# A change to a kernel

A Trainium2 kernel in Tile. Each change is traced through the code before it is run; then its result is given, and at the end why.

## The reference

~~~python
import math
import jax, jax.numpy as jnp
from jax import lax
import numpy as np
D_MODEL = 1024
BATCH = 1
SEQ = 512
DEPTH = 1
CHUNK = 64
LEFT_CHUNKS = 8
BAND = LEFT_CHUNKS + 1
N_HEADS = 16
HEAD_DIM = 64
D_ATTN = N_HEADS * HEAD_DIM
MAX_REL = 128
D_RNN = D_MODEL
N_RG_BLOCKS = 16
RG_BLOCK = D_RNN // N_RG_BLOCKS
CONV_W = 4
RG_C = 8.0
D_FF = ((8 * D_MODEL // 3 + 255) // 256) * 256
IN_COLS = 3 * D_ATTN + 2 * D_RNN + 2 * D_MODEL
EPS = 1e-6
NEG_INF = -1e30
kernel_name = "hybrid_chunked_attn_rglru_gated_block"
def rmsnorm(x, g):
    xf = x.astype(jnp.float32)
    var = jnp.mean(xf * xf, axis=-1, keepdims=True)
    return (xf * lax.rsqrt(var + EPS) * g.astype(jnp.float32)).astype(x.dtype)
def rel_bias_band(table):
    i = jnp.arange(CHUNK)[:, None]
    m = jnp.arange(BAND * CHUNK)[None, :]
    dist = i - m + LEFT_CHUNKS * CHUNK
    idx = jnp.clip(dist, -MAX_REL, MAX_REL) + MAX_REL
    return table[:, idx]
def chunked_band_attention(q, k, v, rel_table):
    B, S, _ = q.shape
    nc = S // CHUNK
    q = q.reshape(B, nc, CHUNK, N_HEADS, HEAD_DIM)
    k = k.reshape(B, nc, CHUNK, N_HEADS, HEAD_DIM)
    v = v.reshape(B, nc, CHUNK, N_HEADS, HEAD_DIM)
    pad = jnp.zeros((B, LEFT_CHUNKS, CHUNK, N_HEADS, HEAD_DIM), k.dtype)
    kp = jnp.concatenate([pad, k], axis=1)
    vp = jnp.concatenate([pad, v], axis=1)
    kb = jnp.concatenate([kp[:, j:j + nc] for j in range(BAND)], axis=2)
    vb = jnp.concatenate([vp[:, j:j + nc] for j in range(BAND)], axis=2)
    scale = 1.0 / math.sqrt(HEAD_DIM)
    s = jnp.einsum('bnqhd,bnkhd->bhnqk', q, kb).astype(jnp.float32) * scale
    s = s + rel_bias_band(rel_table).astype(jnp.float32)[None, :, None, :, :]
    key_chunk = jnp.arange(nc)[:, None] - LEFT_CHUNKS + (jnp.arange(BAND * CHUNK)[None, :] // CHUNK)
    valid = key_chunk >= 0
    s = jnp.where(valid[None, None, :, None, :], s, NEG_INF)
    p = jax.nn.softmax(s, axis=-1).astype(v.dtype)
    o = jnp.einsum('bhnqk,bnkhd->bnqhd', p, vb)
    return o.reshape(B, S, D_ATTN)
def causal_depthwise_conv(x, w, b):
    S = x.shape[1]
    xp = jnp.pad(x, ((0, 0), (CONV_W - 1, 0), (0, 0)))
    y = sum(xp[:, j:j + S] * w[j] for j in range(CONV_W))
    return y + b
def rg_lru(x, w_r, b_r, w_i, b_i, lam):
    B, S, D = x.shape
    xb = x.reshape(B, S, N_RG_BLOCKS, RG_BLOCK)
    r = jax.nn.sigmoid(jnp.einsum('bsnd,nde->bsne', xb, w_r).reshape(B, S, D) + b_r)
    i = jax.nn.sigmoid(jnp.einsum('bsnd,nde->bsne', xb, w_i).reshape(B, S, D) + b_i)
    log_a = -RG_C * r.astype(jnp.float32) * jax.nn.softplus(-lam.astype(jnp.float32))
    a = jnp.exp(log_a)
    mult = jnp.sqrt(-jnp.expm1(2.0 * log_a))
    bx = mult * (i * x).astype(jnp.float32)
    def combine(left, right):
        a1, b1 = left
        a2, b2 = right
        return a1 * a2, a2 * b1 + b2
    _, h = lax.associative_scan(combine, (a, bx), axis=1)
    return h.astype(x.dtype)
def setup_inputs(seed: int = 0) -> dict:
    key = jax.random.key(seed)
    ks = jax.random.split(key, 20)
    L = DEPTH
    def nrm(k, shape, fan_in):
        return jax.random.normal(k, shape, jnp.float32) * (fan_in ** -0.5)
    x = jax.random.normal(ks[0], (BATCH, SEQ, D_MODEL), jnp.float32)
    norm_mix_g = 1.0 + 0.05 * jax.random.normal(ks[1], (L, D_MODEL), jnp.float32)
    w_in = nrm(ks[2], (L, D_MODEL, IN_COLS), D_MODEL)
    b_merge = 0.01 * jax.random.normal(ks[3], (L, 2 * D_MODEL), jnp.float32)
    rel_table = 0.5 * jax.random.normal(ks[4], (L, N_HEADS, 2 * MAX_REL + 1), jnp.float32)
    w_attn_out = nrm(ks[5], (L, D_ATTN, D_MODEL), D_ATTN)
    conv_w = nrm(ks[6], (L, CONV_W, D_RNN), CONV_W)
    conv_b = 0.01 * jax.random.normal(ks[7], (L, D_RNN), jnp.float32)
    w_rg_r = nrm(ks[8], (L, N_RG_BLOCKS, RG_BLOCK, RG_BLOCK), RG_BLOCK)
    b_rg_r = 0.01 * jax.random.normal(ks[9], (L, D_RNN), jnp.float32)
    w_rg_i = nrm(ks[10], (L, N_RG_BLOCKS, RG_BLOCK, RG_BLOCK), RG_BLOCK)
    b_rg_i = 0.01 * jax.random.normal(ks[11], (L, D_RNN), jnp.float32)
    u = jax.random.uniform(ks[12], (L, D_RNN), jnp.float32, 0.9, 0.999)
    a0 = u ** (1.0 / RG_C)
    rg_lambda = jnp.log(a0) - jnp.log1p(-a0)
    w_rnn_out = nrm(ks[13], (L, D_RNN, D_MODEL), D_RNN)
    w_o = nrm(ks[14], (L, D_MODEL, D_MODEL), D_MODEL)
    norm_ffn_g = 1.0 + 0.05 * jax.random.normal(ks[15], (L, D_MODEL), jnp.float32)
    w_ffn_in = nrm(ks[16], (L, D_MODEL, 2 * D_FF), D_MODEL)
    w_ffn_out = nrm(ks[17], (L, D_FF, D_MODEL), D_FF)
    final_norm_g = 1.0 + 0.05 * jax.random.normal(ks[18], (D_MODEL,), jnp.float32)
    return {"x": x, "norm_mix_g": norm_mix_g, "w_in": w_in, "b_merge": b_merge,
            "rel_table": rel_table, "w_attn_out": w_attn_out, "conv_w": conv_w,
            "conv_b": conv_b, "w_rg_r": w_rg_r, "b_rg_r": b_rg_r, "w_rg_i": w_rg_i,
            "b_rg_i": b_rg_i, "rg_lambda": rg_lambda, "w_rnn_out": w_rnn_out, "w_o": w_o,
            "norm_ffn_g": norm_ffn_g, "w_ffn_in": w_ffn_in, "w_ffn_out": w_ffn_out,
            "final_norm_g": final_norm_g}
def reference(x, norm_mix_g, w_in, b_merge, rel_table, w_attn_out, conv_w, conv_b,
              w_rg_r, b_rg_r, w_rg_i, b_rg_i, rg_lambda, w_rnn_out, w_o,
              norm_ffn_g, w_ffn_in, w_ffn_out, final_norm_g):
    h = x
    splits = [D_ATTN, 2 * D_ATTN, 3 * D_ATTN, 3 * D_ATTN + D_RNN,
              3 * D_ATTN + 2 * D_RNN, 3 * D_ATTN + 2 * D_RNN + D_MODEL]
    for l in range(DEPTH):
        xn = rmsnorm(h, norm_mix_g[l])
        u = jnp.einsum('bsd,de->bse', xn, w_in[l])
        q, k, v, xr, gr, ga, gb = jnp.split(u, splits, axis=-1)
        ya = chunked_band_attention(q, k, v, rel_table[l]) @ w_attn_out[l]
        xc = causal_depthwise_conv(xr, conv_w[l], conv_b[l])
        hr = rg_lru(xc, w_rg_r[l], b_rg_r[l], w_rg_i[l], b_rg_i[l], rg_lambda[l])
        yb = (hr * jax.nn.gelu(gr)) @ w_rnn_out[l]
        gates = jax.nn.sigmoid(jnp.concatenate([ga, gb], axis=-1) + b_merge[l])
        g_a, g_b = jnp.split(gates, 2, axis=-1)
        h = h + (g_a * ya + g_b * yb) @ w_o[l]
        hn = rmsnorm(h, norm_ffn_g[l])
        gu = hn @ w_ffn_in[l]
        g, up = jnp.split(gu, 2, axis=-1)
        h = h + (jax.nn.silu(g) * up) @ w_ffn_out[l]
    return rmsnorm(h, final_norm_g)
_drawn_inputs = setup_inputs
def setup_inputs(seed=0):
    import zlib
    import numpy as np
    out = dict(_drawn_inputs(seed))
    spreads = {}
    factors = {'norm_mix_g': 2.9,
     'b_merge': 25.827,
     'conv_b': 3.199,
     'b_rg_r': 38.212,
     'b_rg_i': 34.542,
     'norm_ffn_g': 4.39}
    for name, (base, spread) in spreads.items():
        noise = np.random.default_rng([zlib.crc32(name.encode()), seed]).standard_normal(out[name].shape)
        drawn = base * np.exp(spread * noise) if base else spread * noise
        out[name] = __import__('jax').numpy.asarray(drawn.astype(out[name].dtype))
    for name, factor in factors.items():
        out[name] = (out[name] * factor).astype(out[name].dtype)
    return out
~~~

## The kernel

This version passes the check below. Parts that the changes do not touch are left out, as marked.

~~~python
from contextlib import ExitStack
import concourse.bass as bass
import concourse.tile as tile
from concourse import mybir
from concourse._compat import with_exitstack
from concourse.masks import make_identity
F32 = mybir.dt.float32
F32R = mybir.dt.float32r
AF = mybir.ActivationFunctionType
ALU = mybir.AluOpType
PSUM = bass.MemoryType.PSUM
P = 128
D = 1024
S = 512
KT = D // P
NT = S // P
HEADS = 16
HD = 64
DFF = 2816
FT = DFF // P
MAXREL = 128
EPS = 1e-6
NEG = -1e30
GELU_C = 0.7978845608028654
GELU_A = 0.044715
C_Q, C_K, C_V, C_XR, C_GR, C_GA, C_GB = (i * D for i in range(7))
V_CW, V_CB, V_BR, V_BI, V_LAM, V_BM, V_GF = 0, 32, 40, 48, 56, 64, 80
NV = 88
CW = 256
@with_exitstack
def block_kernel(ctx: ExitStack, tc: tile.TileContext, x, norm_mix_g, w_in, b_merge, rel_table,
# ... lines 32 to 35 left out
    def pool_of(name, bufs=1, side="left"):
        return tc.tile_pool(name=name, bufs=bufs, side=side, reuse_waits="tile")
    def opened(name, bufs=1, side="left"):
        st = ExitStack()
        return st, st.enter_context(pool_of(name, bufs, side))
    cp = ctx.enter_context(pool_of("cp"))
    wp = ctx.enter_context(pool_of("wp", 2))
    tg_ = ctx.enter_context(pool_of("tg", 2))
    xn_stack, xnp = opened("xnT")
    nm_stack, nm = opened("norm")
    rnn_stack, rnp = opened("rnn", 1, "right")
    qk_stack, qkp = opened("qk", 3, "right")
    rw_stack, rw = opened("rw", 2, "right")
    rw2_stack, rw2 = opened("rw2", 2, "right")
    ps = ctx.enter_context(tc.tile_pool(name="ps", bufs=2, space=PSUM))
    dr = ctx.enter_context(tc.tile_pool(name="dr", bufs=1, space=bass.MemoryType.DRAM))
    def f(ap):
        return ap.bitcast(F32)
    def mm_tile(name, tag="mm"):
        return ps.tile([P, S], F32, tag=tag, bufs=4 if tag == "mm" else 2, name=name)
    def mm3(o, sh, sl, mh, ml, start, stop):
        pe.matmul(o, sh, mh, start=start, stop=False)
        pe.matmul(o, sh, ml, start=False, stop=False)
        pe.matmul(o, sl, mh, start=False, stop=stop)
    def split(hi, lo, src):
        act.activation(hi, src, AF.Copy)
        dve.tensor_sub(lo, src, f(hi))
    def split_pair(o, src):
        split(o[:, 0], o[:, 1], src)
    def cols(src, col, width=CW):
        return (src, col, width)
    chunks = []
    index = {}
    strassen = [f"gb{j}" for j in range(2, KT, 2)] + [f"yb{j}" for j in range(0, KT, 2)]
    strassen += [f"f{w}{j}" for j in range(2, FT, 2) for w in "gu"]
    def plan(name, *parts, rows=0, kts=KT):
        index[name] = len(chunks)
        chunks.append((name, parts, rows, kts))
    for j in range(0, KT, 2):
        plan(f"xr{j}", cols(w_in, C_XR + j * P))
        plan(f"gr{j}", cols(w_in, C_GR + j * P))
    def plan_qk(pr):
        plan(f"qk{pr}", cols(w_in, C_Q + pr * P, P), cols(w_in, C_K + pr * P, P))
    def plan_v(gr):
        plan(f"v{gr}", cols(w_in, C_V + gr * CW))
    plan_qk(0)
    for j in range(0, KT, 2):
        plan(f"gb{j}", cols(w_in, C_GB + j * P))
    for j in range(0, KT, 2):
        plan(f"yb{j}", cols(w_rnn_out, j * P))
    plan_v(0)
    for pr in range(1, HEADS // 2):
        plan_qk(pr)
        if pr in (2, 4, 6):
            plan_v(pr // 2)
    for j in range(0, KT, 2):
        plan(f"ga{j}", cols(w_in, C_GA + j * P))
    for j in range(0, KT, 2):
        plan(f"ya{j}", cols(w_attn_out, j * P))
    for cc in (0, 2, 3, 1):
        plan(f"wo{cc}", cols(w_o, cc * CW))
    for j in range(0, FT, 2):
        plan(f"fg{j}", cols(w_ffn_in, j * P))
        plan(f"fu{j}", cols(w_ffn_in, DFF + j * P))
    for cc in range(4):
        for k0 in range(0, FT, KT):
            plan(f"fo{cc}_{k0}", cols(w_ffn_out, cc * CW), rows=k0 * P, kts=min(KT, FT - k0))
    made = []
    whole = slice(0, CW)
    raws = {}
    extra = {}
    def load(name, k):
        _, parts, rows, kts = chunks[index[name]]
        n = min(4, kts - k)
        at = rows + k * P
        pl, bufs = wp, 3
        if name in strassen and name[0] == "f":
            loads[0] += 1
            pl, bufs = (room[0], 1) if loads[0] % 4 == 0 else (wp, 3)
        raw = pl.tile([P, n, CW], F32, tag="raw", bufs=bufs, name=f"raw_{name}_{k}")
        to = 0
        for src, col, width in parts:
            sp.dma_start(out=raw[:, :, to:to + width],
                         in_=src[at:at + n * P, col:col + width].rearrange("(k p) e -> p k e", p=P))
            to += width
        raws[name, k] = raw
# ... lines 122 to 124 left out
    def weight_sums(name):
# ... lines 126 to 128 left out
        r0, r1 = raws.pop((name, 0)), raws.pop((name, 4))
        a11, a21, a12, a22 = r0[:, :, 0:P], r0[:, :, P:CW], r1[:, :, 0:P], r1[:, :, P:CW]
        sc = room[0]
        s21, s34 = (pl.tile([P, 2, 4, P], F32, tag=tag, bufs=1, name=f"{tag}_{name}")
                    for pl, tag in ((tp if name[1] == "b" else sc, "s21"), (sc, "s34")))
        s2, s1, s3, s4 = s21[:, 0], s21[:, 1], s34[:, 0], s34[:, 1]
        dve.tensor_add(s1, a21, a22)
        dve.tensor_sub(s2, s1, a11)
        other = pool if name in ("fg2", "fu2", "fg4") else dve
        other.tensor_sub(s3, a11, a21)
        other.tensor_sub(s4, a12, s2)
        blocks_ = {}
        for group in ((("a11", a11), ("a12", a12)), (("s2", s2), ("s1", s1)), (("s3", s3), ("s4", s4)), (("a22", a22),)):
            pl, tag, bufs = sc, "a22", 1 if name[1] == "b" else 2
            if len(group) == 2:
                slots[0] += name[0] == "f"
                pl, tag, bufs = (sc, "whl", 1) if name[0] == "f" and slots[0] % 5 == 0 else (wp, "whl", 4)
            o = pl.tile([P, len(group), 2, 4, P], F32R, tag=tag, bufs=bufs, name=f"whl_{name}_{group[0][0]}")
            together = group[0][0] in ("s2", "s3") and name != "fg2"
            if together:
                split(o[:, :, 0], o[:, :, 1], (s21 if group[0][0] == "s2" else s34)[:])
            for i, (key, src) in enumerate(group):
                if not together:
                    split(o[:, i, 0], o[:, i, 1], src)
                blocks_[key] = o[:, i]
        return blocks_
    def prefetch(n):
        while len(made) < min(n, len(chunks), index.get(barrier[0], len(chunks))):
            name, parts, rows, kts = chunks[len(made)]
            if name in strassen:
                made.append(weight_sums(name))
                continue
            tiles = []
            for k in range(0, kts, 4):
                n_ = min(4, kts - k)
                if name in extra:
                    hl = extra[name].tile([P, 2, n_, CW], F32R, tag="whl", bufs=4, name=f"whl_{name}_{k}")
                else:
                    hl = wp.tile([P, 2, n_, CW], F32R, tag="whl", bufs=4, name=f"whl_{name}_{k}")
                if (name, k) not in raws:
                    load(name, k)
                raw = raws.pop((name, k))
                if len(made) == 0 and k:
                    act.activation(hl[:, 0], raw[:], AF.Copy)
                    pool.tensor_sub(hl[:, 1], raw[:], f(hl[:, 0]))
                else:
                    split(hl[:, 0], hl[:, 1], raw[:])
                tiles.append(hl)
            made.append(lambda part, k, at, tiles=tiles: tiles[k // 4][:, part, k % 4, at])
    def weights(name, ahead=1):
        prefetch(index[name] + 1 + ahead)
        return made[index[name]]
    def project(o, whl, c, xs, lo=0, hi=S):
        n = len(xs)
        for k in range(n):
            at = slice(c * P, (c + 1) * P)
            mm3(o[:, lo:hi], whl(0, k, at), whl(1, k, at),
                xs[k][:, 0, lo:hi], xs[k][:, 1, lo:hi], k == 0, k == n - 1)
    def block_sums(eng, blk, t, done):
        for i, kh, half, less in ((0, 0, 1, (0, 0)), (1, 1, 1, 0), (3, 1, 0, 1), (2, 1, 1, (0, 1))):
            def terms():
                yield eng.tensor_sub, blk(kh, half, 0), None if less in (0, 1) else blk(*less, 0)
                yield eng.tensor_add, None, blk(kh, half, 1)
                if less not in (0, 1):
                    yield eng.tensor_sub, None, blk(*less, 1)
            for op, one, two in terms():
                n = len(one or two)
                for m in range(n):
                    at = slice(4 // n * m, 4 // n * (m + 1))
                    o = t[i][:, at]
                    op(o, f(one[m]) if one else o, f(two[m]) if two else t[less][:, at])
                    yield
            done(i)
            yield
    def right_side(blk_at, sums):
        out = {f"b{kh + 1}{half + 1}": lambda part, k, kh=kh, half=half: blk_at(kh, half, part, k)
               for kh in range(2) for half in range(2)}
        out.update({f"t{i + 1}": lambda part, k, i=i: sums[i][:, part, k] for i in range(4)})
        return out
    def product(o, w, b, start):
        for k in range(4):
            for i, (wi, bi) in enumerate(((0, 0), (0, 1), (1, 0))):
                pe.matmul(o, w[:, wi, k], b(bi, k), start=start and k == 0 and i == 0,
                          stop=k == 3 and i == 2, skip_group_check=True)
    def block_product(name, i, right, c):
        w = weights(name)
        p = ps.tile([P, 256], F32, tag="mm", bufs=4, name=f"p_{name}")
        q = ps.tile([P, 2, 256], F32, tag="st"[i % 2], bufs=2, name=f"q_{name}")
        a, b = (tg_.tile([P, 2, 256], F32, tag="tg", name=f"keep{n}_{name}") for n in "ab")
        def keep(o, src):
            act.activation(o, src, AF.Copy)
        product(p[:], w["a11"], right["b11"], True)
        keep(a[:, 0], p[:])
        product(q[:, 0], w["a12"], right["b21"], True)
        product(p[:], w["s2"], right["t2"], False)
        keep(a[:, 1], p[:])
        product(q[:, 1], w["s1"], right["t1"], True)
        keep(b[:, 0], q[:, 1])
        product(p[:], w["s3"], right["t3"], False)
        keep(b[:, 1], p[:])
        product(q[:, 1], w["s4"], right["b22"], False)
        dve.tensor_add(c[:, 3], b[:, 0], b[:, 1])
        dve.tensor_add(c[:, 0:2], q[:], a[:])
        product(p[:], w["a22"], right["t4"], False)
        keep(c[:, 2], p[:])
    xt = [nm.tile([P, D], F32, name=f"x{t}") for t in range(NT)]
    for t in range(2):
        sp.dma_start(out=xt[t][:], in_=x[t * P:(t + 1) * P, :])
    idle = tg_.tile([P, S], mybir.dt.bfloat16, tag="tg", name="idle")
    dve.memset(idle[:], 0.0)
    busy = ps.tile([P, S], F32, tag="mm", bufs=4, name="busy")
    for _ in range(16):
        pe.matmul(busy[:], idle[:, 0:P], idle[:], start=True, stop=True)
    gm_r = nm.tile([8, P], F32, name="gm_r")
    act.dma_start(out=gm_r[:], in_=norm_mix_g.rearrange("(t p) -> t p", p=P))
    ident = cp.tile([P, P], F32, name="ident")
    make_identity(nc, ident[:])
    eps_t = cp.tile([P, 1], F32, name="eps_t")
    dve.memset(eps_t[:], EPS)
    warm = cp.tile([P, 1], F32, name="warm")
# ... lines 249 to 255 left out
    for name, w in (("r", w_rg_r), ("i", w_rg_i)):
        raw = nm.tile([P, 8, P], F32, name=f"wrg_raw_{name}")
# ... lines 258 to 262 left out
    vr = nm.tile([NV, P], F32, name="vr")
    sp.dma_start(out=vr[V_CW:V_CW + 32, :], in_=conv_w.rearrange("w (t p) -> (w t) p", p=P))
    for at, vec, n in ((V_CB, conv_b, 8), (V_BR, b_rg_r, 8), (V_BI, b_rg_i, 8), (V_LAM, rg_lambda, 8), (V_BM, b_merge, 16),
                       (V_GF, norm_ffn_g, 8)):
        sp.dma_start(out=vr[at:at + n, :], in_=vec.rearrange("(t p) -> t p", p=P))
    tab = nm.tile([HEADS, 2 * MAXREL + 1], F32, name="tab")
    act.dma_start(out=tab[:], in_=rel_table)
    def rstd(ssq, name):
        sd = cp.tile([P, 1], F32, tag="sd", bufs=4, name=f"sd_{name}")
        act.activation(sd[:], ssq, AF.Sqrt, bias=eps_t[:], scale=1.0 / D)
        rs = cp.tile([P, 1], F32, tag="rs", bufs=4, name=f"rs_{name}")
        dve.reciprocal(rs[:], sd[:])
        return rs
    def norm_half(pl, src, ssq, g, dst, half, name, whole_of=None, then=None):
        xs = []
        for i in range(2):
            t = 2 * half + i
            rs = rstd(ssq[t], f"{name}{t}")
            xsc = pl.tile([P, D], F32, tag="xs", bufs=2, name=f"xs_{name}{t}")
# ... lines 282 to 285 left out
        for jp in range(0, KT, 2):
            pt = ps.tile([P, 2, 256], F32, tag="t", bufs=2, name=f"pt_{name}{half}_{jp}")
# ... lines 288 to 297 left out
    def features(pl, tag, name):
        t = pl.tile([P, KT, 2, S], F32R, tag=tag, name=name)
        return t, [t[:, k] for k in range(KT)]
    ssq = []
    def squares(t):
        junk = nm.tile([P, D], F32, tag="junk", bufs=1, name=f"junk{t}")
        q = cp.tile([P, 1], F32, tag="ssq", bufs=4, name=f"ssq{t}")
        act.activation(junk[:], xt[t][:], AF.Square, accum_out=q[:])
        ssq.append(q[:])
    gm_p = ps.tile([P, S], F32, tag="s", bufs=2, name="gm_p")
    pe.transpose(gm_p[:, 0:8], gm_r[:], ident[0:8, 0:8])
    gm = cp.tile([P, 8], F32, name="gm")
    act.copy(gm[:], gm_p[:, 0:8])
    xn_whole, xnT = features(xnp, "xn", "xnT")
    def xn_at(k, part, half):
        return xnT[k][:, part, half * 256:half * 256 + 256]
# ... lines 314 to 317 left out
    def first_half(name):
        whl = weights(name, 0)
        for c in range(2):
            first[name, c] = mm_tile(f"po_{name}_{c}")
            project(first[name, c], whl, c, xnT, 0, 256)
# ... lines 323 to 327 left out
    vp = ps.tile([P, S], F32, tag="t", bufs=2, name="vp")
    pe.transpose(vp[:, 0:NV], vr[:], ident[0:NV, 0:NV])
    vc = cp.tile([P, NV], F32, name="vc")
    dve.tensor_copy(vc[:], vp[:, 0:NV])
    hb = cp.tile([P, 32], F32, name="hb")
# ... lines 333 to 335 left out
    ext = nm.tile([HEADS, 640], F32, tag="junk", bufs=1, name="ext")
    ext_d = dr.tile([HEADS, 640], F32, name="ext_d")
# ... lines 338 to 340 left out
    def bias_tile(h):
        b = aw.tile([P, S], F32, tag="bias", bufs=2, name=f"bias{h}")
        src = ext_d[h:h + 1, 0:S]
        band = bass.AP(tensor=src.tensor, offset=src.offset, ap=[[1, P], [1, S]])
        sp.dma_start(out=b[:], in_=band)
        pool.memset(b[64:128, 448:512], NEG)
        return b
    def softplus_neg():
        lam = vc[:, V_LAM:V_LAM + 8]
        al = cp.tile([P, 8], F32, name="sp_al")
        act.activation(al[:], lam, AF.Abs)
        e = cp.tile([P, 8], F32, name="sp_e")
        act.activation(e[:], al[:], AF.Exp, scale=-1.0)
        e2 = cp.tile([P, 8], F32, name="sp_e2")
        dve.tensor_scalar(e2[:], e[:], 2.0, None, ALU.add)
        r = cp.tile([P, 8], F32, name="sp_r")
        dve.reciprocal(r[:], e2[:])
        s = cp.tile([P, 8], F32, name="sp_s")
        dve.tensor_mul(s[:], e[:], r[:])
        s2 = cp.tile([P, 8], F32, name="sp_s2")
        dve.tensor_mul(s2[:], s[:], s[:])
        poly = cp.tile([P, 8], F32, name="sp_p")
# ... lines 363 to 369 left out
        neg = cp.tile([P, 8], F32, name="sp_n")
        dve.tensor_scalar(neg[:], lam, -1.0, 0.0, ALU.mult, ALU.max)
        dve.scalar_tensor_tensor(neg[:], poly[:], 2.0, neg[:], ALU.mult, ALU.add)
        sp2 = cp.tile([P, 8], F32, name="sp2")
        dve.tensor_scalar(sp2[:], neg[:], 2.0, None, ALU.mult)
        sp4 = cp.tile([P, 8], F32, name="spm4")
# ... lines 376 to 379 left out
    for name, raw in zip("ri", wrg_raw):
        hl = rw2.tile([P, 2, 8, P], F32R, bufs=1, name=f"wrg_{name}")
# ... lines 382 to 385 left out
    t_stack, tp = opened("sums", 4)
    xn_sums = [None] * 4
    xn_tmp = tp.tile([P, 4, 256], F32, tag="tmp", bufs=1, name="xn_tmp")
    def xn_block(kh, half, part):
        return [xn_whole[:, k:k + 2, part, half * 256:half * 256 + 256] for k in (4 * kh, 4 * kh + 2)]
    def xn_sum(i):
        o = xn_sums[i] = tp.tile([P, 2, 4, 256], F32R, tag="sum", name=f"xn_sum{i}")
        act.activation(o[:, 0], xn_tmp[:], AF.Copy)
        for k in (0, 2):
            pool.tensor_sub(o[:, 1, k:k + 2], xn_tmp[:, k:k + 2], f(o[:, 0, k:k + 2]))
    xn_steps = block_sums(pool, xn_block, [xn_tmp] * 4, xn_sum)
    xn_right = right_side(lambda kh, half, part, k: xn_at(4 * kh + k, part, half), xn_sums)
    u_pairs = []
    def rnn_conv(j, po_xr):
        def tap(w):
            return vc[:, V_CW + 8 * w + j:V_CW + 8 * w + j + 1]
        xc = rw.tile([P, S], F32, tag="xc", name=f"xc{j}")
        act.activation(xc[:], po_xr[:], AF.Identity, bias=vc[:, V_CB + j:V_CB + j + 1], scale=tap(3))
        for d in range(1, 4):
            dve.scalar_tensor_tensor(xc[:, d:S], po_xr[:, 0:S - d], tap(3 - d), xc[:, d:S], ALU.mult, ALU.add)
        xch = rw2.tile([P, 2, S], F32R, tag="xch", name=f"xch{j}")
        act.activation(xch[:, 0], xc[:], AF.Copy)
        pool.tensor_sub(xch[:, 1], xc[:], f(xch[:, 0]))
        return xc, xch
    def rnn_gelu(j, po_gr):
        g = rw.tile([P, S], F32, tag="g", name=f"g{j}")
        act.activation(g[:], po_gr[:], AF.Square, scale=(GELU_C * GELU_A) ** 0.5)
        dve.scalar_tensor_tensor(g[:], g[:], GELU_C, po_gr[:], ALU.add, ALU.mult)
        act.activation(g[:], g[:], AF.Tanh)
        dve.scalar_tensor_tensor(g[:], g[:], 1.0, po_gr[:], ALU.add, ALU.mult)
        return g
    def rnn_gates(j, xc, xch, g):
        gates = []
        for n in range(2):
            po = ps.tile([P, S], F32, tag="s", bufs=2, name=f"rg{j}_{n}")
            mm3(po[:], wrg[n][:, 0, j], wrg[n][:, 1, j], xch[:, 0], xch[:, 1], True, True)
            gt = rw.tile([P, S], F32, tag=f"gt{n}", bufs=(2, 3)[n], name=f"gt{j}_{n}")
# ... lines 423 to 425 left out
        if j % 2 == 0:
            u_pairs.append(rw.tile([P, 2, S], F32, tag="u", bufs=2, name=f"u{j}"))
# ... lines 428 to 431 left out
        a = rw.tile([P, S], F32, tag="a", bufs=3, name=f"a{j}")
# ... lines 433 to 436 left out
    def rnn_scan(j, u, a, ti, g):
        dve.scalar_tensor_tensor(ti[:], ti[:], 0.5, u, ALU.mult, ALU.mult)
        dve.tensor_tensor_scan(u, a[:], ti[:], 0.0, ALU.mult, ALU.add)
        dve.scalar_tensor_tensor(u, u, 0.5, g[:], ALU.mult, ALU.mult)
        if j % 2 == 0:
            rnn_pairs.append(rnp.tile([P, 2, 2, S], F32R, tag="big", bufs=4, name=f"rnn{j}"))
        o = rnn_pairs[-1][:, j % 2]
        act.activation(o[:, 0], u, AF.Copy)
        pool.tensor_sub(o[:, 1], u, f(o[:, 0]))
        return o
# ... lines 447 to 449 left out
    def gates_of(n):
        while len(conv) > n:
            held.append(rnn_gates(*conv.pop(0)))
        if len(held) == 2:
            act.activation(u_pairs[-1][:], u_pairs[-1][:], AF.Sqrt, scale=-1.0)
            while held:
                rnn.append(rnn_scan(*held.pop(0)))
    for j in range(0, KT, 2):
        convs = []
        for c in range(2):
            wx = weights(f"xr{j}", 2)
            if j == 0:
                po = first["xr0", c]
                project(po, wx, c, xnT, 256, S)
            else:
                po = mm_tile(f"po_xr{j + c}")
                project(po, wx, c, xnT)
            convs.append(rnn_conv(j + c, po))
            if j:
                next(xn_steps, None)
                next(xn_steps, None)
            gates_of(1 - c)
        for c in range(2):
            wg = weights(f"gr{j}", 2 if j < 6 else 1)
            if j == 0:
                po = first["gr0", c]
                project(po, wg, c, xnT, 256, S)
            else:
                po = mm_tile(f"po_gr{j + c}", "t")
                project(po, wg, c, xnT)
            conv.append((j + c, *convs[c], rnn_gelu(j + c, po)))
            if j:
                next(xn_steps, None)
                next(xn_steps, None)
    def blocks(ap):
        return ap.rearrange("p (b i) -> p b i", i=P)
    def backwards(ap):
        return blocks(ap)[:, :, ::-1]
    def halves(e):
        own, other = slice(e * HD, e * HD + HD), slice(HD - e * HD, 2 * HD - e * HD)
        return own, other
    qk = {}
    def qk_pool(pr):
        return aw if pr % 2 else qkp
    def q_tile(pr):
        po = mm_tile(f"po_q{pr}")
        project(po, weights(f"qk{pr}"), 0, xnT)
        q = qk_pool(pr).tile([P, 2, S], F32R, tag="qk", bufs=3, name=f"q{pr}")
        for e in range(2):
            own, other = halves(e)
            src = backwards(po[own, :])
            act.activation(blocks(q[own, e]), src, AF.Copy, scale=0.125)
            dve.scalar_tensor_tensor(blocks(q[other, e]), src, 0.125, blocks(f(q[own, e])), ALU.mult, ALU.subtract)
        qk[pr] = [q]
    def k_tile(pr):
        po = mm_tile(f"po_k{pr}")
        project(po, weights(f"qk{pr}"), 1, xnT)
        kh = qk_pool(pr).tile([P, 2, S], F32R, tag="qk", bufs=3, name=f"kh{pr}")
        kl = qk_pool(pr).tile([P, 2, S], F32R, tag="qk", bufs=3, name=f"kl{pr}")
        for e in range(2):
            own, other = halves(e)
            act.activation(kh[own, e], po[own, :], AF.Copy)
            dve.tensor_sub(kl[own, e], po[own, :], f(kh[own, e]))
            act.activation(kh[other, e], po[own, :], AF.Copy)
            pool.tensor_copy(kl[other, e], kl[own, e])
        qk[pr] += [kh, kl]
    def gb_tile(j, o):
        pb = mm_tile(f"po_gb{j}")
        project(pb, weights(f"gb{j - j % 2}", 0), j % 2, xnT)
        gate_b(j, o, pb[:])
    def gate_b(j, o, src):
        act.activation(o, src, AF.Tanh, bias=hb[:, 24 + j:25 + j], scale=0.5)
    for _ in xn_steps:
        pass
    tb = {0: tp.tile([P, 2, S], F32, tag="tmp", bufs=1, name="tb0")}
# ... lines 525 to 529 left out
    gb_tile(1, tb[0][:, 1])
    rw2_stack.close()
    rw_stack.close()
    z_stack, zp = opened("zB", 1, "right")
    gs_stack, gs = opened("gs", 1, "right")
    room[0] = gs
    barrier[0] = "v0"
    prefetch(index["gb2"] + 1)
    def rnn_block(kh, half, part):
        return [o[:, :, part, half * 256:half * 256 + 256] for o in rnn_pairs[2 * kh:2 * kh + 2]]
    rnn_t = [gs.tile([P, 4, 256], F32, name=f"rnn_t{i}") for i in range(4)]
    for _ in block_sums(pool, rnn_block, rnn_t, lambda i: None):
        pass
    zs = [zp.tile([P, 2, S], F32, name=f"zb{j}") for j in range(0, KT, 2)]
    zB = [zs[j // 2][:, j % 2] for j in range(KT)]
    def quarters(t):
        return t[:].rearrange("p a (b c) -> p (a b) c", b=2)
    for j in range(2, KT, 2):
        block_product(f"gb{j}", j // 2, xn_right, quarters(zs[j // 2]))
        for c in range(2):
            gate_b(j + c, zB[j + c], zB[j + c])
        tb[j] = zs[j // 2]
    rnn_sums = []
    for i in range(4):
        rnn_sums.append(tp.tile([P, 2, 4, 256], F32R, tag="sum", name=f"rnn_sum{i}"))
        split(rnn_sums[i][:, 0], rnn_sums[i][:, 1], rnn_t[i][:])
    rnn_right = right_side(lambda kh, half, part, k: rnn[4 * kh + k][:, part, half * 256:half * 256 + 256], rnn_sums)
    for j in range(0, KT, 2):
        y = gs.tile([P, 2, S], F32, tag="y", bufs=1, name=f"yb{j}")
        block_product(f"yb{j}", j // 2, rnn_right, quarters(y))
        dve.scalar_tensor_tensor(zs[j // 2][:], tb[j][:], 1.0, y[:], ALU.add, ALU.mult)
    gs_stack.close()
    t_stack.close()
    barrier[0] = "wo2"
    aw2_stack, aw2 = opened("aw2", 2)
    aw_stack, aw = opened("aw", 2, "right")
    vs = {}
    def v_tile(gr, t):
        wv = weights(f"v{gr}")
        po = mm_tile(f"po_v{gr}_{t}", "mm" if gr else "t")
        for k in range(KT):
            mm3(po[:, 0:256], xnT[k][:, 0, t * P:(t + 1) * P], xnT[k][:, 1, t * P:(t + 1) * P],
                wv(0, k, whole), wv(1, k, whole), k == 0, k == KT - 1)
        v = aw.tile([P, 2, 4, HD], F32R, tag="v", bufs=8, name=f"v{gr}_{t}")
        split(v[:, :, 0::3], v[:, :, 1:3], po[:, 0:256].rearrange("p (a b d) -> p a b d", a=2, b=2))
        vs.setdefault(gr, []).append(v)
    def scores(h):
        pr, e = divmod(h, 2)
        q, kh, kl = qk[pr]
        bias = bias_tile(h)
        lsum = cp.tile([P, NT], F32, tag="lsum", bufs=2, name=f"l{h}")
        nmax = cp.tile([P, NT], F32, tag="nmax", bufs=2, name=f"m{h}")
        rl = cp.tile([P, NT], F32, tag="rl", bufs=2, name=f"rl{h}")
        prob = [aw2.tile([P, (qb + 1) * P], F32, tag=f"p{qb}", name=f"p{h}_{qb}") for qb in range(NT)]
        for qb in range(NT):
            w = (qb + 1) * P
            wm = max(w, 256)
            sc = mm_tile(f"s{h}_{qb}") if qb == 2 else ps.tile([P, S], F32, tag="s", bufs=2, name=f"s{h}_{qb}")
            qs = q[:, e, qb * P:(qb + 1) * P]
            pe.matmul(sc[:, 0:wm], qs, kh[:, e, 0:wm], start=True, stop=False)
            pe.matmul(sc[:, 0:wm], qs, kl[:, e, 0:wm], start=False, stop=True)
            dve.tensor_tensor_reduce(prob[qb][:], sc[:, 0:w], bias[:, S - w:S], -1.0, 3e38, ALU.add, ALU.min, nmax[:, qb:qb + 1])
            act.activation(prob[qb][:], prob[qb][:], AF.Exp, bias=nmax[:, qb:qb + 1], scale=-1.0, accum_out=lsum[:, qb:qb + 1])
        dve.reciprocal(rl[:], lsum[:])
        for qb in range(NT):
            pool.tensor_scalar(prob[qb][:], prob[qb][:], rl[:, qb:qb + 1], 1.0, ALU.mult, ALU.mult)
        return prob
    def transposed(h, prob):
        pp = [aw2.tile([P, 2, S], F32R, tag="pt", bufs=4, name=f"pp{h}_{i}") for i in range(3)]
        pool.memset(f(pp[2][:, :, 256:384]), 0.0)
        for i, kbs in enumerate(((0,), (1,), (2, 3))):
            pt = ps.tile([P, S], F32, tag="t", bufs=2, name=f"pT{h}_{i}")
            for kb in kbs:
                for qb in range(kb, NT):
                    at = qb - min(kb, 2) if kb < 3 else 2
                    pe.transpose(pt[:, at * P:(at + 1) * P], prob[qb][:, kb * P:(kb + 1) * P], ident[:])
            for at, lo, n in (((0, 0, 512),), ((0, 0, 384),), ((0, 0, 256), (384, 256, 128)))[i]:
                split(pp[i][:, 0, at:at + n], pp[i][:, 1, at:at + n], pt[:, lo:lo + n])
        return pp
    aT = []
    aT_pairs = []
    oacc = []
    def weigh(h, pp):
        pr, e = divmod(h, 2)
        own, other = halves(e)
        if e == 0:
            oacc.append(tg_.tile([P, S], F32, tag="tg", name=f"oacc{pr}"))
        acc = oacc[pr]
        po = mm_tile(f"o{h}")
        for kb in range(NT):
            i, lo, n = ((0, 0, 512), (1, 0, 384), (2, 0, 256), (2, 256, 256))[kb]
            st = vs[pr // 2][kb][:, pr % 2, 2 * e:2 * e + 2].rearrange("p a d -> p (a d)")
            for part in range(2):
                pe.matmul(po[:, S - n:S], st, pp[i][:, part, lo:lo + n], start=kb == 0 and part == 0, stop=kb == NT - 1 and part == 1)
        act.activation(acc[own, :], po[other, :], AF.Copy)
        dve.tensor_add(acc[own, :], po[own, :], acc[own, :])
        if e == 1:
            if pr % 2 == 0:
                aT_pairs.append(rnp.tile([P, 2, 2, S], F32R, tag="big", bufs=4, name=f"aT{pr}"))
            o = aT_pairs[-1][:, pr % 2]
            split(blocks(o[:, 0]), blocks(o[:, 1]), backwards(acc[:]))
            aT.append(o)
    ta = []
    def ga_tile(j):
        wa = weights(f"ga{j - j % 2}")
        if j < 4:
            t = aw.tile([P, S], F32, tag="v", bufs=8, name=f"ta{j}")[:]
        elif j % 2 == 0:
            t2 = (aw if j % 4 else qkp).tile([P, 2, S], F32, tag="qk", bufs=3, name=f"ta{j}")
            ta.extend([t2[:, 0], t2[:, 1]])
            t = ta[j]
        else:
            t = ta[j]
        pa = mm_tile(f"po_ga{j}")
        project(pa, wa, j % 2, xnT)
        act.activation(t, pa[:], AF.Tanh, bias=hb[:, 16 + j:17 + j], scale=0.5)
        if j < 4:
            ta.append(t)
    steps = []
    for pr in range(1, HEADS // 2):
        steps.append((1.0, lambda pr=pr: q_tile(pr)))
        steps.append((1.0, lambda pr=pr: k_tile(pr)))
        if pr in (2, 4, 6):
            for t in range(NT):
                steps.append((0.5, lambda pr=pr, t=t: v_tile(pr // 2, t)))
    qkv = sum(s[0] for s in steps)
    for j in range(KT):
        steps.append((1.0, lambda j=j: ga_tile(j)))
    spent = 0.0
    def fill(upto):
        nonlocal spent
        while steps and spent < upto:
            w, what = steps.pop(0)
            what()
            spent += w
# ... lines 665 to 667 left out
    for h in range(HEADS):
        pp = transposed(h, prob)
        if h + 1 < HEADS:
            prob = scores(h + 1)
        if h < 12:
            fill(min(qkv, qkv * (h + 0.9) / 12))
        else:
            fill(qkv + (1, 3, 5, 8)[h - 12])
        weigh(h, pp)
        if h < 12:
            fill(min(qkv, qkv * (h + 1.3) / 12))
        else:
            fill(qkv + (2, 4, 6, 8)[h - 12])
    aw2_stack.close()
    wo_stack, wop = opened("wo", 4)
    extra["wo2"] = extra["wo3"] = wop
    barrier[0] = "fg2"
    _, mT = features(xnp, "xn", "mT")
    for j in range(KT):
        py = mm_tile(f"po_ya{j}")
        project(py, weights(f"ya{j - j % 2}"), j % 2, aT)
        dve.scalar_tensor_tensor(ta[j], ta[j], 1.0, py[:], ALU.add, ALU.mult)
        dve.tensor_add(ta[j], ta[j], zB[j])
        split_pair(mT[j], ta[j])
    aw_stack.close()
    z_stack.close()
    qk_stack.close()
    rnn_stack.close()
    hp = ctx.enter_context(pool_of("h", 1, "right"))
    hn_stack, hnp = opened("hnT", 1, "right")
    ht = [hp.tile([P, D], F32, name=f"h{t}") for t in range(NT)]
    for t in range(NT):
        act.dma_start(out=ht[t][:], in_=x[t * P:(t + 1) * P, :])
    x32_stack, x32p = opened("x32", 1, "right")
    bl = {(kh, half): (x32p if (kh, half) == (0, 1) else hnp).tile([P, 2, 4, 256], F32R, name=f"hn{kh}{half}")
          for kh in range(2) for half in range(2)}
    x32 = [x32p.tile([P, 2, S], F32, name=f"x32_{i}") for i in range(4)]
    def f_at(k, half):
        return x32[k // 2][:, k % 2, half * 256:half * 256 + 256]
    def hn_at(k, part, half):
        return bl[k // 4, half][:, part, k % 4]
    hsq = []
    prefetch(index["wo1"] + 1)
    for t in range(NT):
        q4 = cp.tile([P, 4], F32, tag="hsq4", bufs=2, name=f"hsq4_{t}")
        for cc in (0, 2, 3, 1) if t == 0 else range(4):
            wo = weights(f"wo{cc}", 0)
            po = mm_tile(f"po_h{cc}_{t}")
            for k in range(KT):
                mm3(po[:, 0:CW], mT[k][:, 0, t * P:(t + 1) * P], mT[k][:, 1, t * P:(t + 1) * P],
                    wo(0, k, whole), wo(1, k, whole), k == 0, k == KT - 1)
            hs = ht[t][:, cc * CW:(cc + 1) * CW]
            dve.scalar_tensor_tensor(hs, po[:, 0:CW], 0.5, hs, ALU.mult, ALU.add)
            junk = tg_.tile([P, CW], F32, tag="tg", name=f"hj{t}_{cc}")
            act.activation(junk[:], hs, AF.Square, accum_out=q4[:, cc:cc + 1])
        q = cp.tile([P, 1], F32, tag="ssq", bufs=4, name=f"hsq{t}")
        dve.tensor_reduce(q[:], q4[:], mybir.AxisListType.X, ALU.add)
        hsq.append(q[:])
        if t == 1:
            norm_half(x32p, ht, hsq, gf, hn_at, 0, "ffn", f_at)
    wo_stack.close()
    xn_stack.close()
    acp = ctx.enter_context(pool_of("act", 13))
    bt_stack, btp = opened("bt")
    act2 = []
    def act_tile(j):
        o = acp.tile([P, 2, S], F32, tag="act", name=f"act{j}")
        act2.append(o)
        return o
    def swiglu_gate(pg, j):
        tg = tg_.tile([P, S], F32, tag="tg", name=f"tf{j}")
        act.activation(tg[:], pg[:], AF.Silu)
        return tg
    def project_half(o, whl, c, half):
        at = slice(c * P, (c + 1) * P)
        for k in range(KT):
            mm3(o[:, half * 256:half * 256 + 256], whl(0, k, at), whl(1, k, at),
                hn_at(k, 0, half), hn_at(k, 1, half), k == 0, k == KT - 1)
    first = [mm_tile(f"po_f{i}") for i in range(4)]
    for i, name in enumerate(("fg0", "fg0")):
        project_half(first[i], weights(name), i % 2, 0)
    norm_half(x32p, ht, hsq, gf, hn_at, 1, "ffn", f_at, AF.Silu)
    for i, name in enumerate(("fu0", "fu0")):
        project_half(first[2 + i], weights(name, 0), i % 2, 0)
    def sums(name):
        t = acp.tile([P, 4, 256], F32, tag="act", name=f"sum_{name}")
        return t
    def of_x(kh, half, i):
        return x32[2 * kh + i][:, :, half * 256:half * 256 + 256]
    def halves_of(dst, op, in0, in1):
        for i in range(2):
            op(dst[:, 2 * i:2 * i + 2], in0(i), in1(i))
    def own_half(t):
        return lambda i: t[:, 2 * i:2 * i + 2]
    t1, t2, t3, t4 = (sums(f"t{i}") for i in range(1, 5))
# ... lines 763 to 767 left out
    for i, t in enumerate((t1, t2, t3, t4)):
        o = btp.tile([P, 2, 4, 256], F32R, name=f"bt{i}")
# ... lines 770 to 774 left out
    sc_stack, sc = opened("sc", 2)
# ... lines 776 to 785 left out
    def split_act(i):
        o = act2[i]
        pl, bufs = (acp, 13) if i == 0 else (ohp, 6) if i < 7 else (op, 4)
        hi = pl.tile([P, 2, S], F32R, tag="act", bufs=bufs, name=f"act_hi{i}")
        lo = acp.tile([P, 2, S], F32R, tag="act", bufs=13, name=f"act_lo{i}")
        act.activation(hi[:], o[:], AF.Copy)
        (pool if i in (0, 1, 2, 4) else dve).tensor_sub(lo[:], o[:], f(hi[:]))
        for c in range(2):
            actT[2 * i + c] = (hi[:, c], lo[:, c])
    for j in range(2, FT, 2):
        if j == FT - 2:
            split_act(0)
        g, u = (sc.tile([P, 4, 256], F32, tag=f"c{w}", name=f"c_{w}{j}") for w in "gu")
# ... lines 799 to 812 left out
    g_fin = op.tile([P, D], F32, bufs=1, name="g_fin")
    act.dma_start(out=g_fin[:], in_=final_norm_g.partition_broadcast(P))
    osq = [cp.tile([P, 4], F32, name=f"osq{t}") for t in range(NT)]
    def out_tile(cc, t, po, k0, wf):
        for k in range(min(KT, FT - k0)):
            kk = k0 + k
            mm3(po[:, 0:CW], actT[kk][0][:, t * P:(t + 1) * P], actT[kk][1][:, t * P:(t + 1) * P],
                wf(0, k, whole), wf(1, k, whole), kk == 0, kk == FT - 1)
    def h_out(cc, t, po):
        hs = ht[t][:, cc * CW:(cc + 1) * CW]
        dve.tensor_add(hs, po[:, 0:CW], hs)
        junk = op.tile([P, CW], F32, tag="junk", bufs=2, name=f"oj{t}_{cc}")
        act.activation(junk[:], hs, AF.Square, accum_out=osq[t][:, cc:cc + 1])
        pool.tensor_mul(hs, hs, g_fin[:, cc * CW:(cc + 1) * CW])
    ks = list(range(0, FT, KT))
    for cc in range(3):
        tags = ((("mm", 4),) * 4, (("s", 2), ("s", 2), ("t", 2), ("t", 2)))[cc % 2]
        pos = [ps.tile([P, S], F32, tag=tag, bufs=nb, name=f"po_out{cc}_{t}") for t, (tag, nb) in enumerate(tags)]
        for k0 in ks:
# ... lines 832 to 840 left out
    for t in range(NT):
        po = ps.tile([P, S], F32, tag="s" if t < 2 else "t", bufs=2, name=f"po_out3_{t}")
        for k0, wf in zip(ks, wfs):
            out_tile(3, t, po, k0, wf)
        part = cp.tile([P, 1], F32, tag="part", bufs=2, name=f"part{t}")
# ... lines 846 to 849 left out
        junk = op.tile([P, CW], F32, tag="junk", bufs=2, name=f"oj{t}_3")
        act.activation(junk[:], hs, AF.Square, accum_out=osq[t][:, 3:4])
        dve.tensor_mul(hs, hs, g_fin[:, 3 * CW:])
        sd = cp.tile([P, 1], F32, tag="sd", bufs=4, name=f"osd{t}")
        act.activation(sd[:], osq[t][:, 3:4], AF.Sqrt, bias=part[:], scale=1.0 / D)
        rs = cp.tile([P, 1], F32, tag="rs", bufs=4, name=f"ors{t}")
# ... lines 856 to 860 left out
_INS = ["x", "norm_mix_g", "w_in", "b_merge", "rel_table", "w_attn_out", "conv_w", "conv_b", "w_rg_r", "b_rg_r",
        "w_rg_i", "b_rg_i", "rg_lambda", "w_rnn_out", "w_o", "norm_ffn_g", "w_ffn_in", "w_ffn_out", "final_norm_g"]
def kernel(**inputs):
# ... lines 864 to 868 left out
    for name in _INS:
# ... lines 870 to 873 left out
        args.append(nc.dram_tensor(f"in_{name}_dram", a.shape, mybir.dt.from_np(a.dtype), kind="ExternalInput").ap())
    args.append(nc.dram_tensor("out_0_dram", (S, D), F32, kind="ExternalOutput").ap())
# ... lines 876 to 880 left out
~~~

## The check

Each version is built for the chip and then run in the instruction-level simulator with its race detector on. The run must end, and the outputs must be finite and agree with the reference within bounds. A version can fail by a data race, a semaphore race, a deadlock, NaN or inf, wrong values, a read of memory that it has not written, or a refusal by the build. The simulator fills memory that was never written with NaN and refuses most reads of bytes that still belong to an earlier tile. Tile gives a tile its slot at its first write; tiles of one tag take their slots in the order in which the code first writes them, while other ready work may be reordered; a deadlock over slots is found when the kernel is built. The race detector takes semaphore waits and drains, with what follows from them, as order. Queue order serves between TensorE's matmuls and transposes, except in the row-tile case below; on another engine it does not order a compute instruction's write after an earlier compute instruction's read, whatever the distance. It also counts as data races, when nothing orders them, two engines on one PSUM bank and 32-partition quadrant, reads included; two matmuls from different row tiles of one tiling mode into one bank and quadrant; and two Pool instructions in which different Q7 cores both read or both write the same 16 partitions, the cores being counted from each operand's start partition. A wait on an engine's compute instruction covers its earlier compute instructions. Most reads of SBUF or PSUM bytes last written under another tensor's name are refused, padding included.

## Change 1, to the kernel above

~~~diff
--- before.py
+++ after.py
@@ -66,7 +66,7 @@
         return (src, col, width)
     chunks = []
     index = {}
-    strassen = [f"gb{j}" for j in range(2, KT, 2)] + [f"yb{j}" for j in range(0, KT, 2)]
+    strassen = [f"gb{j}" for j in range(2, KT, 2)] + [f"ga{j}" for j in range(0, KT - 2, 2)] + [f"yb{j}" for j in range(0, KT, 2)]
     strassen += [f"f{w}{j}" for j in range(2, FT, 2) for w in "gu"]
     def plan(name, *parts, rows=0, kts=KT):
         index[name] = len(chunks)
@@ -81,6 +81,8 @@
     plan_qk(0)
     for j in range(0, KT, 2):
         plan(f"gb{j}", cols(w_in, C_GB + j * P))
+    for j in range(0, KT - 2, 2):
+        plan(f"ga{j}", cols(w_in, C_GA + j * P))
     for j in range(0, KT, 2):
         plan(f"yb{j}", cols(w_rnn_out, j * P))
     plan_v(0)
@@ -88,8 +90,7 @@
         plan_qk(pr)
         if pr in (2, 4, 6):
             plan_v(pr // 2)
-    for j in range(0, KT, 2):
-        plan(f"ga{j}", cols(w_in, C_GA + j * P))
+    plan("ga6", cols(w_in, C_GA + 6 * P))
     for j in range(0, KT, 2):
         plan(f"ya{j}", cols(w_attn_out, j * P))
     for cc in (0, 2, 3, 1):
@@ -130,7 +131,7 @@
         a11, a21, a12, a22 = r0[:, :, 0:P], r0[:, :, P:CW], r1[:, :, 0:P], r1[:, :, P:CW]
         sc = room[0]
         s21, s34 = (pl.tile([P, 2, 4, P], F32, tag=tag, bufs=1, name=f"{tag}_{name}")
-                    for pl, tag in ((tp if name[1] == "b" else sc, "s21"), (sc, "s34")))
+                    for pl, tag in ((sc if name[0] == "f" else tp, "s21"), (sc, "s34")))
         s2, s1, s3, s4 = s21[:, 0], s21[:, 1], s34[:, 0], s34[:, 1]
         dve.tensor_add(s1, a21, a22)
         dve.tensor_sub(s2, s1, a11)
@@ -139,7 +140,7 @@
         other.tensor_sub(s4, a12, s2)
         blocks_ = {}
         for group in ((("a11", a11), ("a12", a12)), (("s2", s2), ("s1", s1)), (("s3", s3), ("s4", s4)), (("a22", a22),)):
-            pl, tag, bufs = sc, "a22", 1 if name[1] == "b" else 2
+            pl, tag, bufs = sc, "a22", 1 + (name[0] == "f")
             if len(group) == 2:
                 slots[0] += name[0] == "f"
                 pl, tag, bufs = (sc, "whl", 1) if name[0] == "f" and slots[0] % 5 == 0 else (wp, "whl", 4)
@@ -178,12 +179,12 @@
     def weights(name, ahead=1):
         prefetch(index[name] + 1 + ahead)
         return made[index[name]]
-    def project(o, whl, c, xs, lo=0, hi=S):
+    def project(o, whl, c, xs, lo=0, hi=S, k0=0, last=True):
         n = len(xs)
-        for k in range(n):
+        for k in range(k0, n):
             at = slice(c * P, (c + 1) * P)
             mm3(o[:, lo:hi], whl(0, k, at), whl(1, k, at),
-                xs[k][:, 0, lo:hi], xs[k][:, 1, lo:hi], k == 0, k == n - 1)
+                xs[k][:, 0, lo:hi], xs[k][:, 1, lo:hi], k == 0, last and k == n - 1)
     def block_sums(eng, blk, t, done):
         for i, kh, half, less in ((0, 0, 1, (0, 0)), (1, 1, 1, 0), (3, 1, 0, 1), (2, 1, 1, (0, 1))):
             def terms():
@@ -517,6 +518,8 @@
         pb = mm_tile(f"po_gb{j}")
         project(pb, weights(f"gb{j - j % 2}", 0), j % 2, xnT)
         gate_b(j, o, pb[:])
+    def gate_a(j, o, src):
+        act.activation(o, src, AF.Tanh, bias=hb[:, 16 + j:17 + j], scale=0.5)
     def gate_b(j, o, src):
         act.activation(o, src, AF.Tanh, bias=hb[:, 24 + j:25 + j], scale=0.5)
     for _ in xn_steps:
@@ -531,13 +534,14 @@
     rw2_stack.close()
     rw_stack.close()
     z_stack, zp = opened("zB", 1, "right")
+    ta_stack, tap = opened("ta", 1, "right")
     gs_stack, gs = opened("gs", 1, "right")
     room[0] = gs
     barrier[0] = "v0"
     prefetch(index["gb2"] + 1)
     def rnn_block(kh, half, part):
         return [o[:, :, part, half * 256:half * 256 + 256] for o in rnn_pairs[2 * kh:2 * kh + 2]]
-    rnn_t = [gs.tile([P, 4, 256], F32, name=f"rnn_t{i}") for i in range(4)]
+    rnn_t = [gs.tile([P, 4, 256], F32, tag=f"rnn_t{i}", name=f"rnn_t{i}") for i in range(4)]
     for _ in block_sums(pool, rnn_block, rnn_t, lambda i: None):
         pass
     zs = [zp.tile([P, 2, S], F32, name=f"zb{j}") for j in range(0, KT, 2)]
@@ -549,13 +553,19 @@
         for c in range(2):
             gate_b(j + c, zB[j + c], zB[j + c])
         tb[j] = zs[j // 2]
+    ta_pairs = [tap.tile([P, 2, S], F32, name=f"ta{j}") for j in range(0, KT - 2, 2)]
+    ta = [t[:, c] for t in ta_pairs for c in range(2)]
+    for j in range(0, KT - 2, 2):
+        block_product(f"ga{j}", j // 2, xn_right, quarters(ta_pairs[j // 2]))
+        for c in range(2):
+            gate_a(j + c, ta[j + c], ta[j + c])
     rnn_sums = []
     for i in range(4):
         rnn_sums.append(tp.tile([P, 2, 4, 256], F32R, tag="sum", name=f"rnn_sum{i}"))
         split(rnn_sums[i][:, 0], rnn_sums[i][:, 1], rnn_t[i][:])
     rnn_right = right_side(lambda kh, half, part, k: rnn[4 * kh + k][:, part, half * 256:half * 256 + 256], rnn_sums)
     for j in range(0, KT, 2):
-        y = gs.tile([P, 2, S], F32, tag="y", bufs=1, name=f"yb{j}")
+        y = gs.tile([P, 2, S], F32, tag="rnn_t0", name=f"yb{j}")
         block_product(f"yb{j}", j // 2, rnn_right, quarters(y))
         dve.scalar_tensor_tensor(zs[j // 2][:], tb[j][:], 1.0, y[:], ALU.add, ALU.mult)
     gs_stack.close()
@@ -629,22 +639,17 @@
             o = aT_pairs[-1][:, pr % 2]
             split(blocks(o[:, 0]), blocks(o[:, 1]), backwards(acc[:]))
             aT.append(o)
-    ta = []
     def ga_tile(j):
-        wa = weights(f"ga{j - j % 2}")
-        if j < 4:
-            t = aw.tile([P, S], F32, tag="v", bufs=8, name=f"ta{j}")[:]
-        elif j % 2 == 0:
-            t2 = (aw if j % 4 else qkp).tile([P, 2, S], F32, tag="qk", bufs=3, name=f"ta{j}")
-            ta.extend([t2[:, 0], t2[:, 1]])
-            t = ta[j]
-        else:
-            t = ta[j]
+        if j % 2 == 0:
+            t = qkp.tile([P, 2, S], F32, tag="qk", bufs=3, name=f"ta{j}")
+            ta.extend(t[:, c] for c in range(2))
         pa = mm_tile(f"po_ga{j}")
-        project(pa, wa, j % 2, xnT)
-        act.activation(t, pa[:], AF.Tanh, bias=hb[:, 16 + j:17 + j], scale=0.5)
-        if j < 4:
-            ta.append(t)
+        project(pa, weights(f"ga{j - j % 2}"), j % 2, xnT)
+        gate_a(j, ta[j], pa[:])
+    py_first = []
+    def ya_start(j):
+        py_first.append(mm_tile(f"po_ya{j}"))
+        project(py_first[j], weights("ya0"), j, aT[:KT - 1], last=False)
     steps = []
     for pr in range(1, HEADS // 2):
         steps.append((1.0, lambda pr=pr: q_tile(pr)))
@@ -653,8 +658,7 @@
             for t in range(NT):
                 steps.append((0.5, lambda pr=pr, t=t: v_tile(pr // 2, t)))
     qkv = sum(s[0] for s in steps)
-    for j in range(KT):
-        steps.append((1.0, lambda j=j: ga_tile(j)))
+    steps += [(1.0, lambda: ga_tile(6)), (1.0, lambda: ga_tile(7)), (1.0, lambda: ya_start(0)), (1.0, lambda: ya_start(1))]
     spent = 0.0
     def fill(upto):
         nonlocal spent
@@ -669,27 +673,26 @@
         pp = transposed(h, prob)
         if h + 1 < HEADS:
             prob = scores(h + 1)
-        if h < 12:
-            fill(min(qkv, qkv * (h + 0.9) / 12))
-        else:
-            fill(qkv + (1, 3, 5, 8)[h - 12])
+        fill(qkv * (h + 0.9) / 13 if h < 13 else qkv + h - 12)
         weigh(h, pp)
-        if h < 12:
-            fill(min(qkv, qkv * (h + 1.3) / 12))
-        else:
-            fill(qkv + (2, 4, 6, 8)[h - 12])
+        fill(min(qkv, qkv * (h + 1.3) / 13) if h < 15 else qkv + 4)
     aw2_stack.close()
     wo_stack, wop = opened("wo", 4)
     extra["wo2"] = extra["wo3"] = wop
     barrier[0] = "fg2"
     _, mT = features(xnp, "xn", "mT")
     for j in range(KT):
-        py = mm_tile(f"po_ya{j}")
-        project(py, weights(f"ya{j - j % 2}"), j % 2, aT)
+        if j < 2:
+            py = py_first[j]
+            project(py, weights("ya0"), j, aT, k0=KT - 1)
+        else:
+            py = mm_tile(f"po_ya{j}")
+            project(py, weights(f"ya{j - j % 2}"), j % 2, aT)
         dve.scalar_tensor_tensor(ta[j], ta[j], 1.0, py[:], ALU.add, ALU.mult)
         dve.tensor_add(ta[j], ta[j], zB[j])
         split_pair(mT[j], ta[j])
     aw_stack.close()
+    ta_stack.close()
     z_stack.close()
     qk_stack.close()
     rnn_stack.close()
~~~

### Trace

**Step 1. The diff, in order.**
- `strassen` gains `ga0, ga2, ga4` between `gb` and `yb`. `plan` puts them there too, and `ga6` stays before `ya0`.
- `weight_sums`: `s21` goes to `sc` only for names starting with `f`, and `a22` bufs becomes `1 + (name[0] == "f")`.
- `project` gains `k0` and `last`.
- `gate_a` is new: ScalarE tanh with bias column 16+j.
- Pool `ta` (right side) has three tiles `[P,2,S]`. `rnn_t` gets tags `rnn_t0..3`, and `y` takes tag `rnn_t0`.
- Three block products for `ga` run before `rnn_sums`.
- `ga_tile` serves only j=6,7 and writes qkp tag `qk`. `ya_start` opens two `mm` banks early.
- The fill schedule is spread over 13 heads. The ya loop finishes the two open groups, and `ta_stack` closes.

**Step 2. Names and pools.** The old test `name[1] == "b"` selected gb and yb, and the new tests select every non-f name. So ga takes `s21` from `tp` and `a22` from `gs` with one buffer, and f keeps `sc` and two. The same tag with two different bufs in `gs` does not arise. `tp` and `gs` close after the yb loop, and the ga products precede it. Right-side closing order is aw, ta, zB, qk, rnn, the reverse of opening. Closed.

**Step 3. Prefetch.** With `barrier[0] = "v0"`, the plan gives gb2, gb4, gb6, ga0, ga2, ga4, yb0. `weights("gb6")` prepares ga0, and `weights("ga4")` prepares yb0. Each product holds three wp `whl` slots of four plus `a22`. Can the next chunk's second pair block for ever? It waits for readers in the current product, whose operands are already made. ScalarE's `keep` copies do not depend on that split and may be scheduled first. No cycle. Part of `weight_sums` is left out; the list order at least matches the plan order.

**Step 4. Space.** In KiB per partition, during the ga products.
- Left: wp 4×8+3×4=44, tg 4, xnT 32, tp 32+4+4=40, giving 120.
- Right: rnn 32, qk 12, zB 16, ta 12, gs 16+4+4=24, giving 96.
- Sum 216 plus cp, or 221184 bytes plus cp.

This exceeds the 208 that the Trainium skill's SBUF page gives as usable after the descriptor scratch, so the constant needs resolving. In the kernel before the change, the moment when `xn_steps` ends has right side rnn 32, qk 12, rw 4+4+4+6+8+6=32, rw2 8+16=24, giving 100. The left has 120, or 116 if `s21` is not yet counted. That is 216 to 220 plus the same cp, and it fits. The new peak does not exceed it.

Attention: left 44+4+32+26=106, right 32+12+16+12+32=104, giving 210. With `wo` (32) replacing aw2 (26) it is 216 again, equal or below. It fits by the same measure.

**Step 5. `rnn_t0` shared with `y`.** Both are 4096 bytes with one buffer. The last readers of `rnn_t[0]` are the ScalarE and VectorE halves of `split` for `rnn_sum0`, written in code before `yb0`. `y`'s first write is in `block_product`, so its slot waits for both. Do later `rnn_t` sums read t0? `block_sums` was drained by the `for` loop earlier. All four quarters of `y` are written (`c[:, 3]`, `0:2`, `2`) before the read.

**Step 6. `xn_sums` against `rnn_sums`.** Tag `sum` has four slots. The ga products read `xn_right`, so the move keeps `rnn_sums` after the last of them in code. rnn_sum0 waits for ga4's matmuls, which need only yb-independent data. No loop. `q` tags for ga are s, t, s (i=0,1,2), with two banks each.

**Step 7. ga values.** `quarters(ta_pairs[..])` has the layout used for `zs`. `gate_a` applies tanh in place with `hb[:, 16+j]` and scale 0.5, the formula formerly in `ga_tile`. List `ta` holds 6 entries, and `ga_tile(6)` extends it to 8, so `ta[6]` and `ta[7]` exist.

**Step 8. Fill counts.** qkv = 14 + 6 = 20. Cumulative ends: k1 2, k2 4, v1 6, k3 8, k4 10, v2 12, k5 14, k6 16, v3 18, k7 20.
- Needs of `scores(2pr)`, at the fill before it: 20·1.3/13=2.0 (pr 1), 5.08≥4, 8.15≥8, 11.2≥10, 14.3≥14, 17.4≥16, and 20 for pr 7. For 8.15, k3 starts at spent 7, so it runs.
- Needs of weigh: weigh(4) 7.5≥6, weigh(8) 13.7≥12, weigh(12) 19.8≥18.

Nothing is read before it exists.

**Step 9. Slot order under the slower fill.** q4 reuses pr 2's qkp slots, last read in `scores(5)` at h=4. q4 starts past 8: the first fill at h=4 is 7.5 and the second 8.15, after `scores(5)`. q5 starts at h=7 (12.15), after `scores(7)` at h=6. q6 starts at the end of h=8 (14.3), after `scores(9)`. q7 starts at h=11 (18.3), after `scores(11)`. v2 starts at h=6, after weigh(3), and v3 at h=10, after weigh(7). ga6 runs at h=13, after `scores(13)` in h=12 last read pr 6. All reuse points to earlier code.

**Step 10. `ya_start`.** h=13 reaches 21 (ga6), h=14 reaches 22 (ga7), h=15 reaches 23 (`ya_start(0)`) before `weigh(15)`. Is `aT[6]` there? Odd heads 1..13 append seven entries, so `aT[:7]` is full. After `weigh(15)` the fill to 24 runs `ya_start(1)`, still sliced to 7. The early part has start at k=0 and no stop. The later part has k0=7, so start is False and stop is set at k=7. All eight k are summed once.

**Step 11. Banks of the open groups.** The `mm` tag has four one-bank slots. po_ya0, o15 and po_ya1 take three, and po_ya2 a fourth. The next waits for o15 or ya0, neither needing it. The PSUM page of the Trainium skill says `first_mm` clears bits only in its own bank and quadrants, so other banks' starts leave the open sums alone. The two groups never share a bank.

**Step 12. ya weights.** `weights("ya0")` also prepares ya2: two tiles each, four slots. ya4 needs ya0's slots and is requested at j=2, after both finishing projections in code. mT takes xnT's slot after ga7, which precedes it. wo2 remains behind the barrier until `wop` exists.

**Step 13. Weighing.** No fault was found. The riskiest new access is the finishing projection onto `py_first[j]` after other matmuls have started groups. It closes with `project(py, weights("ya0"), j, aT, k0=KT - 1)`, whose start is False, in a bank still held by its tile. Remaining doubt lies in the left-out part of `weight_sums` and the tight space. The forecast is a pass.

Verdict before the run: it passes the check (chance of passing: 87 in 100).

### Result

The version passed the check.

## Why change 1 passed

A near version gave wrong values:

~~~text
output 0 (1, 512, 1024): relative error 7.935e-02 (under 2e-2 is asked for); farthest at (0, 1, 324): 0.4278537929058075 for -0.1293862760066986
~~~

From that version to this one:

~~~diff
--- before.py
+++ after.py
@@ -650,5 +650,5 @@
     def ya_start(j):
         py_first.append(mm_tile(f"po_ya{j}"))
-        project(py_first[j], weights("ya0"), j, aT, last=False)
+        project(py_first[j], weights("ya0"), j, aT[:KT - 1], last=False)
     steps = []
     for pr in range(1, HEADS // 2):
~~~

The early part of `ya` is opened while the last attention pair may or may not exist. `fill(qkv + h - 12)` at h=15 reaches 23 and runs `ya_start(0)` before `weigh(15)`, when `aT` has seven entries. `fill(... else qkv + 4)` then runs `ya_start(1)` after `weigh(15)`, when it has eight. The slice `aT[:KT - 1]` makes `project` take k = 0 to 6 in both cases. The later `project(py, weights("ya0"), j, aT, k0=KT - 1)` adds k = 7 once with start False.

The near version passes the whole `aT`. There j=0 stays right, because only seven entries exist. For j=1 the loop covers k = 0 to 7, and the finishing call adds k = 7 a second time onto the same open PSUM sum. That gives finite, wrong values in feature columns 128 to 255 of `ya` (the partitions of `po_ya1`), which `w_o` spreads over the output. This fits the message: relative error 7.935e-02 against 2e-2, with no NaN, race or build refusal. The deciding rule comes from the code, which fixes when the list grows and where each k range ends. The PSUM page adds that a matmul without `first_mm` accumulates where the bit is set.

On a chip. No chip run of this version is shown, and a pass in the simulator leaves that open.

The trace in hindsight. The forecast was right. Step 10 decided it: it placed `ya_start(0)` before `weigh(15)` and `ya_start(1)` after it, and closed the second with "still sliced to 7", which is exactly what the near version lacks. Step 13 named the finishing projection as the riskiest access and cited its False start; the slice in step 10 is the other half. A recount of the fill values, pool sizes and slot reuse agrees. Step 3 rested partly on the left-out part of `weight_sums` and on free reordering of the ScalarE copies, step 4 on an unformed `cp` total and a comparison with the passing kernel, and step 7 on the left-out filling of `hb`. The pass settles that slots and space were accepted by the build.

To carry over. When an accumulation is split into an early and a finishing call over a Python list that is still growing, work out the list's length at each early call and check that the early range ends exactly where the finishing `k0` begins.
